# A change to a kernel

A Trainium2 kernel in raw Bass. Each change is traced through the code before it is run; then its result is given, and at the end why.

## The inputs

From the reference program:

~~~python
D_MODEL = 1024
BATCH = 1
SEQ = 512
DEPTH = 2
DEC_BATCH = 8
DEC_SEQ = 16
PAST_LEN = 1024
CHUNK = 64
N_MIXERS = 2
N_ATTN = (DEPTH + 1) // 2
N_GMLP = DEPTH // 2
N_HEADS = 8
HEAD_DIM = D_MODEL // N_HEADS
N_KV_HEADS = 2
ROPE_FRAC_DIV = 4
ROPE_THETA = 500000.0
N_IDX_HEADS = 8
IDX_DIM = 64
TOPK_MAX = 256
Q_BLOCK = 128
O_Q = N_HEADS * HEAD_DIM
O_K = O_Q + N_KV_HEADS * HEAD_DIM
O_V = O_K + N_KV_HEADS * HEAD_DIM
O_QI = O_V + N_IDX_HEADS * IDX_DIM
O_KI = O_QI + IDX_DIM
ATTN_PROJ = O_KI + N_IDX_HEADS
D_GM = D_MODEL
GM_GROUPS = 8
GM_CHUNK = 128
D_FF = 2816
CONV_W = 3
PLE_DIM = 256
EPS = 1e-6
NEG_INF = -1e30
kernel_name = 'hybrid_dsa_gmlp_streaming_step'
_drawn_inputs = setup_inputs
def setup_inputs(seed: int = 0) -> dict:
    key = jax.random.key(seed)
    ks = jax.random.split(key, 32)
    f32 = jnp.float32
    def nrm(k, shape, scale):
        return jax.random.normal(k, shape, f32) * scale
    def gain(k, shape):
        return 1.0 + 0.05 * jax.random.normal(k, shape, f32)
    return {
        'x_prompt': nrm(ks[0], (BATCH, SEQ, D_MODEL), 1.0),
        'x_sample': nrm(ks[1], (DEC_BATCH, DEC_SEQ, D_MODEL), 1.0),
        'cache_k': nrm(ks[2], (N_ATTN, DEC_BATCH, PAST_LEN, N_KV_HEADS, HEAD_DIM), 1.0),
        'cache_v': nrm(ks[3], (N_ATTN, DEC_BATCH, PAST_LEN, N_KV_HEADS, HEAD_DIM), 1.0),
        'cache_kidx': nrm(ks[4], (N_ATTN, DEC_BATCH, PAST_LEN, IDX_DIM), 1.0),
        'state_ffn_conv': nrm(ks[5], (DEPTH, DEC_BATCH, CONV_W - 1, 2 * D_FF), 1.0),
        'p_prompt': nrm(ks[6], (DEPTH, BATCH, SEQ, PLE_DIM), 1.0),
        'p_sample': nrm(ks[7], (DEPTH, DEC_BATCH, DEC_SEQ, PLE_DIM), 1.0),
        'norm_mix': gain(ks[8], (DEPTH, D_MODEL)),
        'attn_w_in': nrm(ks[9], (N_ATTN, D_MODEL, ATTN_PROJ), D_MODEL ** -0.5),
        'attn_q_norm': gain(ks[10], (N_ATTN, HEAD_DIM)),
        'attn_k_norm': gain(ks[11], (N_ATTN, HEAD_DIM)),
        'attn_w_out': nrm(ks[12], (N_ATTN, N_HEADS * HEAD_DIM, D_MODEL), (N_HEADS * HEAD_DIM) ** -0.5),
        'gmlp_w_in': nrm(ks[13], (N_GMLP, D_MODEL, 2 * D_GM), D_MODEL ** -0.5),
        'gmlp_v_norm': gain(ks[14], (N_GMLP, D_GM)),
        'gmlp_w_spatial': nrm(ks[15], (N_GMLP, GM_GROUPS, GM_CHUNK, GM_CHUNK), GM_CHUNK ** -0.5),
        'gmlp_b_spatial': gain(ks[16], (N_GMLP, GM_GROUPS, GM_CHUNK)),
        'gmlp_w_out': nrm(ks[17], (N_GMLP, D_GM, D_MODEL), D_GM ** -0.5),
        'norm_ffn': gain(ks[18], (DEPTH, D_MODEL)),
        'ffn_w_up': nrm(ks[19], (DEPTH, D_MODEL, 2 * D_FF), D_MODEL ** -0.5),
        'ffn_conv_w': nrm(ks[20], (DEPTH, CONV_W, 2 * D_FF), CONV_W ** -0.5),
        'ffn_conv_b': nrm(ks[21], (DEPTH, 2 * D_FF), 0.01),
        'ffn_w_down': nrm(ks[22], (DEPTH, D_FF, D_MODEL), D_FF ** -0.5),
        'norm_ple': gain(ks[23], (DEPTH, D_MODEL)),
        'ple_w_gate': nrm(ks[24], (DEPTH, D_MODEL, D_MODEL), D_MODEL ** -0.5),
        'ple_w_proj': nrm(ks[25], (DEPTH, PLE_DIM, D_MODEL), PLE_DIM ** -0.5),
    }
def setup_inputs(seed=0):
    import zlib
    import numpy as np
    out = dict(_drawn_inputs(seed))
    spreads = {}
    factors = {'attn_q_norm': 6.177, 'ffn_conv_b': 6.374, 'norm_ple': 5.291, 'gmlp_b_spatial': 2.678}
    for name, (base, spread) in spreads.items():
        noise = np.random.default_rng([zlib.crc32(name.encode()), seed]).standard_normal(out[name].shape)
        drawn = base * np.exp(spread * noise) if base else spread * noise
        out[name] = __import__('jax').numpy.asarray(drawn.astype(out[name].dtype))
    for name, factor in factors.items():
        out[name] = (out[name] * factor).astype(out[name].dtype)
    return out
~~~

## The kernel

This version passes the check below. Parts that the changes do not touch are left out, as marked.

~~~python
from contextlib import ExitStack
import concourse.bass as bass
from concourse import mybir
F32, F32R, BF16 = mybir.dt.float32, mybir.dt.float32r, mybir.dt.bfloat16
ACT = mybir.ActivationFunctionType
ALU = mybir.AluOpType
AX = mybir.AxisListType.X
P = 128
D = 1024
KC = D // P
TP, NB, TQ = 512, 8, 16
TS = NB * TQ
T = TP + TS
TT = T // P
PAST = 1024
KEYS = PAST + TQ
H, G, R = 8, 2, 4
HI = 8
DI = 64
FF = 2816
FC = FF // P
PARTS = (8, 8, 6)
PC = 2
WU = 256
# ... lines 25 to 27 left out
NEG = -1e30
TAKEN = -3e38
TOPK_P, TOPK_S = 128, 256
ZQ, ZK, ZV, ZQI, ZKI, ZW, ZEND = 0, 1024, 1280, 1536, 2048, 2112, 2120
PADW = 2 + TP + NB * (2 + TQ) + 16
CW = TP + NB * (2 + TQ)
def counts(keys):
    return {k: n + 1 for n, k in enumerate(keys)}
# ... lines 36 to 44 left out
PH = phases()
UNITS = [(name, i, k) for name, ks in PH for i, k in enumerate(ks)]
# ... lines 47 to 54 stand in the diff
for _k, _w in zip(UNITS, WIDTH):
    OFFSET.append(OFFSET[-1] + P * _k[2] * _w)
OPERANDS = ["mix0", "attn", "ffn0", "ple0", "mix1", "gate", "ffn1", "ple1"]
NORMS = ["mix0", "ffn0", "ple0", "mix1", "ffn1", "ple1"]
def bass_hybrid_step(nc, weights, xT_in, pT_in, gains_in, qkgain_in, rope_in, ident_in, onehot_in, qeq_in,
                     keyT_in, val_in, kidxT_in, pastT_in, convw_in, vgain_in, spat_in, spat_s_in, sbias_in,
                     yT_out, k_out, v_out, ki_out, gv_out, conv_out):
    with ExitStack() as ctx:
        def sb(name, shape, dt=F32, stack=ctx):
            return stack.enter_context(nc.sbuf_tensor(name, shape, dt))
        def sem(name):
            return ctx.enter_context(nc.semaphore(name))
        xT = sb("xT", [P, KC, T])
        w_raw = [sb(f"w_raw{i}", [P, KC * WU]) for i in range(2)]
        square = sb("square", [P, 2, T])
# ... lines 70 to 72 left out
        ident = sb("ident", [P, P])
# ... lines 74 to 85 left out
        vtok = sb("vtok", [P, TT, G * P], F32, at)
        qiT = sb("qiT", [P, HI // 2, TP], F32, at)
        q_smp = sb("q_smp", [P, NB, H * TQ], F32, at)
        qi_blk = sb("qi_blk", [P, NB, P], F32, at)
        kiT = sb("kiT", [P, T], F32, at)
        wi = sb("wi", [P, TT, HI], F32, at)
        pj = ExitStack()
# ... lines 93 to 96 left out
        z = [sb(f"z{i}", [P, TT, WU], F32, pj) for i in range(2)]
        zs = sb("zs", [P, TT, WU], F32, pj)
        z_ki = sb("z_ki", [P, T], F32, pj)
# ... lines 100 to 112 stand in the diff
        probs = [sb(f"probs{i}", [P, KEYS], F32, ad) for i in range(2)]
        probsT = [sb(f"probsT{i}", [P, 9, P], F32, ad) for i in range(2)]
# ... lines 115 to 121 stand in the diff
        guess = sb("guess", [P, 2], mybir.dt.int32, ad)
        ad.close()
# ... lines 124 to 157 left out
        def w_hi(u):
            return slots_hi[u >= BASE["attn_out"]][u % 2]
        def w_lo(u):
            return slots_lo[u >= BASE["attn_out"]][u % 2]
        psum = ctx.enter_context(nc.psum_tensor("psum", [P, 8, 512], F32))
        flat = psum[:, :, :].rearrange("p b c -> p (b c)")
# ... lines 164 to 169 stand in the diff
        by_dve = [u for u in range(NU) if u not in by_act and u not in by_proj]
        off_part = [sum(PARTS[:q]) for q in range(len(PARTS))]
        up_unit = {(l, off_part[q] + i): FIRST[f"up{l}{q}"] + i
# ... lines 173 to 179 stand in the diff
        op_keys = [(s, n) for s in OPERANDS for n in range(KC)]
        op_hi, n_op_hi = sem("op_hi"), counts(op_keys)
# ... lines 182 to 188 left out
        s_const = sem("s_const")
        s_const_pool = sem("s_const_pool")
        col_sum, n_col_sum = sem("col_sum"), counts(["mix0", "mix1"])
        col_ms, n_col_ms = sem("col_ms"), counts(["mix0", "mix1"])
        col_rms, n_col_rms = sem("col_rms"), counts(["mix0", "mix1"])
        col_inv, n_col_inv = sem("col_inv"), counts(["mix0", "mix1"])
        row_norms = [s for s in NORMS if s != "mix0"]
# ... lines 196 to 209 stand in the diff
        summed_heads, n_summed_heads = sem("summed_heads"), counts(range(n_pi))
        s_kidx = [sem("s_kidx0"), sem("s_kidx1")]
        kidx_new, n_kidx_new = sem("kidx_new"), counts(range(NB))
        s_attc = sem("s_attc")
        pool_zero, n_pool_zero = sem("pool_zero"), counts(["w_sel"])
        w_rows_ready, n_w_rows_ready = sem("w_rows_ready"), counts([0])
        w_rows_turned, n_w_rows_turned = sem("w_rows_turned"), counts([0])
        w_sel_ready, n_w_sel_ready = sem("w_sel_ready"), counts([0])
        sel_done, n_sel_done = sem("sel_done"), counts(range(NB))
# ... lines 219 to 221 left out
        NA = len(att)
        NPA = NA - NB
# ... lines 224 to 271 left out
        def seqs(ap):
            return ap.rearrange("p (b q) -> p b q", b=NB)
        def f32(ap):
            return ap.bitcast(F32)
        def padded(ap, n):
            return ap[:, TP:TP + n * (TQ + 2)].rearrange("p (i e) -> p i e", e=TQ + 2)[:, :, 0:2]
        def chunks(width, size=512):
            return [(c, min(size, width - c)) for c in range(0, width, size)]
# ... lines 280 to 291 stand in the diff
            sp.dma_start(xT[:, 0:2, :], xT_in[:, 0:2, :]).then_inc(s_x[0], 16)
            load_unit(0)
            for i in range(1, 4):
                sp.dma_start(xT[:, 2 * i:2 * i + 2, :], xT_in[:, 2 * i:2 * i + 2, :]).then_inc(s_x[i], 16)
            sp.dma_start(ident[:, :], ident_in).then_inc(s_const, 16)
            sp.dma_start(rope[:, :, :], rope_in).then_inc(s_const, 16)
            sp.dma_start(qkgain[:, :, :], qkgain_in).then_inc(s_const, 16)
            load_unit(1)
            sp.dma_start(convw[:, :, :, :], convw_in).then_inc(s_const, 16)
            sp.dma_start(pastT[:, :, :], pastT_in[:, 0]).then_inc(s_past, 16)
# ... lines 302 to 304 left out
            sp.dma_start(onehot[:, :], onehot_in).then_inc(s_attc, 16)
            sp.dma_start(qeq[:, :], qeq_in).then_inc(s_attc, 16)
# ... lines 307 to 324 left out
            for l in range(2):
# ... lines 326 to 329 left out
                for u in range(done, first_ple):
# ... lines 331 to 334 left out
                    name, i, _ = UNITS[u - 1]
# ... lines 336 to 343 left out
                sp.wait_ge(h_lo, n_h_lo[l, FC - 1])
                sp.wait_ge(tail, n_tail[l, FC - 1])
                sp.dma_start(p_raw[:, :, :], pT_in[:, l]).then_inc(s_p, 16)
# ... lines 347 to 349 left out
            for n in range(KC):
                sp.wait_ge(x_ready, n_x_ready["out", n])
                sp.dma_start(yT_out[:, n, :], xT[:, n, :]).then_inc(s_y, 16)
            sp.wait_ge(s_y, 16 * KC)
        def attention_pe(pe):
            after_projection(pe)
            def sel(b):
                pe.wait_ge(relu_ready, n_relu_ready[n_pi + 3 * b + 2])
                for c, (k0, w) in enumerate(chunks(KEYS)):
                    last = pe.matmul(psum[:, 4 + c, 0:w], w_sel[:, P * b:P * b + P], probs[b % 2][:, k0:k0 + w],
# ... lines 360 to 385 stand in the diff
                if kind == "p":
                    if s >= 3:
                        pe.wait_ge(exp_done, n_exp_done[s - 3])
                    else:
                        pe.wait_ge(relu_ready, len(n_relu_ready))
# ... lines 391 to 453 left out
        def _(pe):
# ... lines 455 to 460 left out
                    pe.wait_ge(free_dve, n_free_dve[u - 1, j])
            def product_b(u, hi, lo, split, ready=None):
# ... lines 463 to 469 stand in the diff
                        if ready and j == 0:
                            ready(k)
# ... lines 472 to 477 left out
                    extra(u, j)
            def product_a(u, hi, lo, ready=None):
# ... lines 480 to 486 stand in the diff
                        out = psum[:, 2 * j + t % 4 // 2, WU * (t % 2):WU * (t % 2) + w]
                        for k in range(KC):
                            if ready and t == 0:
                                ready(k)
# ... lines 491 to 502 stand in the diff
                        for i in range(2):
                            last = pe.matmul(psum[0:WKI, i, 0:T // 2], w[:, k, :], x[:, k, i * T // 2:(i + 1) * T // 2],
# ... lines 505 to 508 left out
                pe.wait_ge(free_act, n_free_act[u, 0])
                for t in range(TT):
                    last = pe.transpose(psum[:, 2, WKI * t:WKI * t + WKI], z_ki[0:WKI, P * t:P * t + P],
                                        ident[0:WKI, 0:WKI])
                last.then_inc(product, 1)
# ... lines 514 to 520 stand in the diff
                        free(u, c)
                    else:
# ... lines 523 to 536 left out
            def col_stats(norm):
                pe.wait_ge(summed, n_summed[norm, KC - 1])
                for t in range(TT):
                    last = pe.matmul(psum[:, 5, t:t + 1], square_sum[:, P * t:P * t + P], ones[:, 0:1],
                                     start=True, stop=True)
                last.then_inc(col_sum, 1)
            def turn(i):
# ... lines 544 to 558 stand in the diff
                    if i == 0:
                        pe.wait_ge(s_const, 16 * 5)
                        pe.wait_ge(s_const_pool, 2)
# ... lines 562 to 567 stand in the diff
                if name in ("up00", "up10") and i == 0 and j == 0:
                    row_stats(f"ffn{name[2]}")
                if name == "gmlp_u":
                    n = 2 * i + j
                    if n >= 1:
                        mix(n - 1)
                    if n == KC - 1:
                        mix(n)
# ... lines 576 to 615 left out
                    product_b(FIRST[f"ple{l}"] + 1 + i, a_hi, a_lo, T // 2, operand(f"ple{l}") if i == 0 else None)
        def attention_act(act, split_hi):
# ... lines 618 to 635 stand in the diff
                   .then_inc(relu_ready, 1)
            act.wait_ge(sel_done, len(n_sel_done))
            act.wait_ge(score_min, n_score_min[0])
            act.activation(score_s[:, :], flat[:, 2048:2048 + KEYS], ACT.Identity, bias=found[:, 0:1]).then_inc(score_taken, 1)
            def turn_out_probs(s):
# ... lines 641 to 644 left out
                if kind == "p":
                    w = a + 1
                    src = psum[:, 3 + s % 3, 0:P * w].rearrange("p (i r) -> p i r", r=P)
                    act.activation(probsT[s % 2][:, 0:w, :], src, ACT.Copy).then_inc(pt_taken, 1)
                else:
                    act.activation(probsT[s % 2][:, 0:8, :], flat[:, 1536:2560].rearrange("p (i r) -> p i r", r=P), ACT.Copy)
                    act.activation(probsT[s % 2][0:TQ, 8, :], flat[0:TQ, 2560:2688], ACT.Copy).then_inc(pt_taken, 1)
# ... lines 652 to 724 left out
        def _(act):
# ... lines 726 to 737 left out
            def square_x(norm, n):
# ... lines 739 to 741 left out
                act.activation(square[:, k % 2, :], xT[:, n, :], ACT.Square).then_inc(squared, 1)
            def root_row(norm):
                act.wait_ge(row_sum, n_row_sum[norm])
                act.activation(rms[:, :].rearrange("p (a t) -> p a t", a=2), psum[:, 6:8, 0:T // 2], ACT.Sqrt,
                               bias=eps[:, 0:1], scale=1.0 / D).then_inc(row_rms, 1)
# ... lines 747 to 755 left out
            for n in range(KC):
                square_x("mix0", n)
# ... lines 758 to 763 stand in the diff
                if i == 0:
                    root_col("mix0")
# ... lines 766 to 774 stand in the diff
                    turn_out(i - 1)
                    act.wait_ge(product, n_product[i, 1])
                    for t in range(TT):
                        last = act.activation(dst[:, t, 0:WKI], psum[:, 2, WKI * t:WKI * t + WKI], ACT.Copy,
                                              scale=rcol[:, 4, t:t + 1])
                    last.then_inc(free_act, 1)
                    return
                for j, tiles in enumerate((range(4), (4,))):
                    act.wait_ge(product, n_product[i, j])
                    for t in tiles:
                        last = act.activation(dst[:, t, :],
# ... lines 786 to 808 stand in the diff
                            last = act.activation(qi_blk[a:a + DI, :, c:c + TQ], seqs(src[a:a + DI, TP:T]), ACT.Copy)
                    else:
                        last = act.activation(kiT[:, :], src, ACT.Copy)
                    last.then_inc(turned_out, 1)
            for i in range(9):
                project(i)
                if i >= 1 and i != KI:
# ... lines 816 to 822 stand in the diff
                split_hi(FIRST["attn_out"] + i + 1)
# ... lines 824 to 826 left out
            act.wait_ge(product, n_product[LAST["attn_out"], 1])
# ... lines 828 to 890 left out
        def padded18(ap):
# ... lines 892 to 898 stand in the diff
                last = dve.tensor_tensor(w_rows[:, 64 * par:64 * par + 64].rearrange("p (h q) -> p h q", q=TQ),
                                         qeq[:, :].unsqueeze(1).broadcast_to([P, 4, TQ]),
# ... lines 901 to 914 stand in the diff
                link(dve.tensor_scalar(guess[:, 1:2], found[:, 1:2], TOPK_S - 0.5, float(1 << bit), ALU.is_lt, ALU.mult))
# ... lines 916 to 918 left out
            def hide_samples():
# ... lines 920 to 924 left out
                link(dve.tensor_scalar(found[:, 3:4], found[:, 2:3], -1.0, float(TOPK_S), ALU.mult, ALU.add))
                link(dve.scalar_tensor_tensor(out=found_eq, in0=found_rank[:, :], scalar=found[:, 3:4], in1=found_eq,
# ... lines 927 to 954 stand in the diff
            def inverse_sum(s):
                dve.wait_ge(exp_done, n_exp_done[s])
                dve.reciprocal(stat[:, 3, s:s + 1], stat[:, 2, s:s + 1]).then_inc(sum_inverse, 1)
            def row_max(s):
                if s:
                    inverse_sum(s - 1)
                kind, a, h = att[s]
                src = psum[:, s % 3, 0:P * (a + 1)] if kind == "p" else flat[:, 0:KEYS]
                dve.wait_ge(logits, n_logits[s])
# ... lines 964 to 989 stand in the diff
                row_max(s)
                if s == NPA + 1:
# ... lines 992 to 994 left out
        def _(dve):
            links = [0]
            def link(ins):
                links[0] += 1
                ins.then_inc(chain, 1)
                dve.wait_ge(chain, links[0])
            def split_lo(u):
                if u >= NU:
                    return
                n = (OFFSET[u + 1] - OFFSET[u]) // P
                dve.wait_ge(w_hi_ready, n_w_hi_ready[u])
                dve.tensor_tensor(w_lo(u)[:, 0:n], w_raw[u % 2][:, 0:n], f32(w_hi(u)[:, 0:n]), ALU.subtract)\
                   .then_inc(w_lo_ready, 1)
# ... lines 1008 to 1029 left out
            def rotate(zz, heads, width, half, tab, copies=1):
# ... lines 1031 to 1037 left out
                dve.tensor_tensor(tmp[1], x2, sin, ALU.mult)
                dve.tensor_tensor(tmp[2], x2, cos, ALU.mult)
# ... lines 1040 to 1048 stand in the diff
                if i == V:
# ... lines 1050 to 1056 stand in the diff
                    dve.tensor_reduce(hstat[:, 0, :], sh, AX, ALU.add).then_inc(head_sum, 1)
# ... lines 1058 to 1065 stand in the diff
                    link(dve.tensor_scalar(wi[:, :, :], zz[:, :, DI:DI + HI], float(HI) ** -0.5, None, ALU.mult))
                    link(rotate(zz, 1, DI, 8, 32))
# ... lines 1068 to 1075 stand in the diff
                dve.wait_ge(product, n_product[u, j])
                xn = halves(xT[:, n, :])
                dve.tensor_tensor(xn, bank2(j, T // 2), xn, ALU.add).then_inc(free_dve, 1)
# ... lines 1079 to 1191 left out
        def keep_tail(pool, l, c):
            if l and c == 0:
                pool.wait_ge(s_tails, 16)
            for j in range(2):
                pool.wait_ge(free_dve, n_free_dve[up_unit[l, c], j])
                ins = pool.tensor_copy(tails[:, j * FC + c, :].rearrange("p (i e) -> p i e", e=2),
# ... lines 1198 to 1208 left out
        def _(pool):
            pool.memset(ones[:, :], 1.0).then_inc(s_const_pool, 1)
            pool.memset(eps[:, :], EPS).then_inc(s_const_pool, 1)
            pool.memset(qi_blk[:, :, :], 0.0).then_inc(s_const_pool, 1)
            def add_squares(norm):
                for n in range(KC):
# ... lines 1215 to 1218 left out
                    if n == 0:
# ... lines 1220 to 1225 left out
                        ins = pool.tensor_copy(square_sum[:, :], square[:, k % 2, :])
                    else:
# ... lines 1228 to 1243 stand in the diff
                if b >= 2:
                    pool.wait_ge(idx_ready, n_idx_ready[n_pi + 3 * (b - 2) + 2])
                pool.tensor_copy(kidx_b[b % 2][:, PAST:KEYS], kiT[:, TP + TQ * b:TP + TQ * b + TQ]).then_inc(kidx_new, 1)
            pool.wait_ge(idx_ready, len(n_idx_ready))
            for b in range(NB):
                if b >= 2:
                    pool.wait_ge(logits, n_logits[NPA + b - 2])
                pool.tensor_copy(key_b[b % 2][:, :, PAST:KEYS], kT[:, :, TP + TQ * b:TP + TQ * b + TQ]).then_inc(key_new, 1)
            add_squares("ffn0")
            for l in range(2):
# ... lines 1254 to 1263 left out
                for c in range(FC):
                    if c >= 2:
                        pool.wait_ge(conv_done, n_conv_done[l, c - 2, 1])
                    for j in range(2):
                        ch = j * FC + c
                        ins = pool.tensor_copy(conv_in[c % 2][j][:, TP + 2:TP + 2 + NB * (TQ + 2)]
                                               .rearrange("p (b e) -> p b e", e=TQ + 2)[:, :, 0:2],
                                               pastT[:, ch, :].rearrange("p (b e) -> p b e", e=2))
                    ins.then_inc(pads, 1)
# ... lines 1273 to 1277 left out
                add_squares(f"ple{l}")
                if l == 0:
# ... lines 1280 to 1286 stand in the diff
    import concourse.bacc as _bacc
    from concourse import mybir as _mybir
# ... lines 1289 to 1324 left out
    for half, r in ((16, 32), (8, 16)):
# ... lines 1326 to 1384 left out
~~~

## The check

Each version is built for the chip and then run in the instruction-level simulator with its race detector on. The run must end, and the outputs must be finite and agree with the reference within bounds. A version can fail by a data race, a semaphore race, a deadlock, NaN or inf, wrong values, a read of memory that it has not written, or a refusal by the build. The simulator fills memory that was never written with NaN and refuses most reads of bytes that still belong to an earlier tile. The race detector takes semaphore waits and drains, with what follows from them, as order. Queue order serves between TensorE's matmuls and transposes, except in the row-tile case below; on another engine it does not order a compute instruction's write after an earlier compute instruction's read, whatever the distance. It also counts as data races, when nothing orders them, two engines on one PSUM bank and 32-partition quadrant, reads included; two matmuls from different row tiles of one tiling mode into one bank and quadrant; and two Pool instructions in which different Q7 cores both read or both write the same 16 partitions, the cores being counted from each operand's start partition. A wait on an engine's compute instruction covers its earlier compute instructions. Most reads of SBUF or PSUM bytes last written under another tensor's name are refused, padding included.

## Change 1, to the kernel above

~~~diff
--- before.py
+++ after.py
@@ -47,8 +47,9 @@
 BASE = {}
 for _n, (_name, _i, _k) in enumerate(UNITS):
     BASE.setdefault(_name, _n)
-QK, QI, KI, V = 4, 5, 7, 8
-ZSTART = [ZQ, ZQ + WU, ZQ + 2 * WU, ZQ + 3 * WU, ZK, ZQI, ZQI + WU, ZKI, ZV]
+KI, Q, KU, V = 2, 3, 7, 8
+ZSTART = [ZQI, ZQI + WU, ZKI, ZQ, ZQ + WU, ZQ + 2 * WU, ZQ + 3 * WU, ZK, ZV]
+FIRST_IDX = 4
 WKI = ZEND - ZKI
 WIDTH = [D if k == PC else WKI if (name, i) == ("qkv", KI) else WU for name, i, k in UNITS]
 OFFSET = [0]
@@ -100,13 +101,15 @@
         rope = sb("rope", [P, TT, 48], F32, pj)
         qkgain = sb("qkgain", [P, 2, P], F32, pj)
         hstat = sb("hstat", [P, 3, TT * 2], F32, pj)
+        score_p = [None] + [sb(f"score_p{j}", [P, (j + 1) * P], F32, pj) for j in range(1, 4)]
+        relu_p = [sb(f"relu_p{i}", [P, TP], F32, pj) for i in range(2)]
+        best = sb("best", [P, 4, 8], F32, pj)
         pj.close()
         ad = ExitStack()
         key_b = [sb(f"key_b{i}", [P, G, KEYS], F32, ad) for i in range(2)]
         val_b = [sb(f"val_b{i}", [P, 9, G * P], F32, ad) for i in range(2)]
         kidx_b = [key_b[0][:, i, :] for i in range(2)]
         score_s = sb("score_s", [P, KEYS], F32, ad)
-        score_p = [None] + [sb(f"score_p{j}", [P, (j + 1) * P], F32, ad) for j in range(1, 4)]
         bias_s = sb("bias_s", [P, KEYS], BF16, ad)
         bias_p = [sb(f"bias_p{j}", [P, (j + 1) * P], BF16, ad) for j in range(4)]
         onehot = sb("onehot", [P, NB * P], BF16, ad)
@@ -115,7 +118,6 @@
         qeq = sb("qeq", [P, TQ], F32, ad)
         w_rows = sb("w_rows", [P, P], F32, ad)
         w_sel = sb("w_sel", [P, NB * (P + TQ)], F32, ad)
-        best = sb("best", [P, 4, 8], F32, ad)
         stat = sb("stat", [P, 4, 40], F32, ad)
         found = sb("found", [P, 8], F32, ad)
         found_rank = sb("found_rank", [P, KEYS], F32, ad)
@@ -164,6 +166,7 @@
         NU = len(UNITS)
         FIRST = {name: BASE[name] for name, _ in PH}
         LAST = {name: BASE[name] + len(ks) - 1 for name, ks in PH}
+        by_pool = list(range(2, LAST["qkv"] + 1))
         by_proj = [u for u, (name, _, k) in enumerate(UNITS) if k == PC]
         parts_of = [KC if u in by_proj else 2 for u in range(NU)]
         by_act = [u for u, (name, _, _) in enumerate(UNITS) if name in ("qkv", "gmlp_v")]
@@ -173,7 +176,8 @@
                    for l in range(2) for q, n in enumerate(PARTS) for i in range(n)}
         w_loaded = [sem("w_loaded0"), sem("w_loaded1")]
         w_hi_ready, n_w_hi_ready = sem("w_hi_ready"), counts(range(NU))
-        w_lo_ready, n_w_lo_ready = sem("w_lo_ready"), counts(range(NU))
+        w_lo_ready, n_w_lo_ready = sem("w_lo_ready"), counts([u for u in range(NU) if u not in by_pool])
+        w_lo_pool, n_w_lo_pool = sem("w_lo_pool"), counts(by_pool)
         product, n_product = sem("product"), counts([(u, j) for u in range(NU) for j in range(parts_of[u])])
         free_act, n_free_act = sem("free_act"), counts([(u, j) for u in by_act for j in range(2)])
         free_dve, n_free_dve = sem("free_dve"), counts([(u, j) for u in by_dve for j in range(2)])
@@ -196,14 +200,15 @@
         row_sum, n_row_sum = sem("row_sum"), counts(row_norms)
         row_rms, n_row_rms = sem("row_rms"), counts(row_norms)
         chain = sem("dve_chain")
-        head_sum, n_head_sum = sem("head_sum"), counts(range(5))
-        head_rms, n_head_rms = sem("head_rms"), counts(range(5))
+        head_sum, n_head_sum = sem("head_sum"), counts(range(Q, V))
+        head_rms, n_head_rms = sem("head_rms"), counts(range(Q, V))
         z_done, n_z_done = sem("z_done"), counts(range(V))
-        turned, n_turned = sem("turned"), counts([(i, e) for i in range(V) for e in range(2 if i < KI else 1)])
+        turned, n_turned = sem("turned"), counts([(i, e) for i in range(V) for e in range(1 if i == KI else 2)])
         turned_out, n_turned_out = sem("turned_out"), counts(list(n_turned))
-        s_kvout = sem("s_kvout")
+        s_kout = sem("s_kout")
+        s_vout = sem("s_vout")
         s_kiout = sem("s_kiout")
-        idx_items = [("p", j, h) for j in (1, 2, 3) for h in range(HI)] + [("s", b, c) for b in range(NB) for c in range(3)]
+        idx_items = [("p", j, h) for j in (3, 2, 1) for h in range(HI)] + [("s", b, c) for b in range(NB) for c in range(3)]
         n_pi = 3 * HI
         idx_ready, n_idx_ready = sem("idx_ready"), counts(range(len(idx_items)))
         relu_ready, n_relu_ready = sem("relu_ready"), counts(range(len(idx_items)))
@@ -280,12 +285,17 @@
         def after_projection(eng):
             eng.wait_ge(free_act, n_free_act[LAST["qkv"], 1])
             eng.wait_ge(turned_out, len(n_turned_out))
-            eng.wait_ge(s_kiout, 32)
+            eng.wait_ge(s_kout, 32)
+        def lower_part(eng, u):
+            if u in by_pool:
+                eng.wait_ge(w_lo_pool, n_w_lo_pool[u])
+            else:
+                eng.wait_ge(w_lo_ready, n_w_lo_ready[u])
         @block.sync
         def _(sp):
             def load_unit(u):
                 if u >= 2:
-                    sp.wait_ge(w_lo_ready, n_w_lo_ready[u - 2])
+                    lower_part(sp, u - 2)
                 n = OFFSET[u + 1] - OFFSET[u]
                 sp.dma_start(w_raw[u % 2][:, 0:n // P],
                              weights[OFFSET[u]:OFFSET[u + 1]].rearrange("(p c) -> p c", p=P)).then_inc(w_loaded[u % 2], 16)
@@ -360,26 +370,22 @@
                                      start=(b == 0), stop=(b == NB - 1))
                 last.then_inc(sel_done, 1)
             for n, (kind, a, c) in enumerate(idx_items):
-                if n >= 4:
-                    pe.wait_ge(relu_ready, n_relu_ready[n - 4])
                 if kind == "p":
-                    half = DI * (c % 2)
-                    pe.matmul(psum[:, n % 4, 0:P * (a + 1)], qiT[half:half + DI, c // 2, P * a:P * a + P],
-                              kiT[half:half + DI, 0:P * (a + 1)], start=True, stop=True).then_inc(idx_ready, 1)
-                    if n == 8:
-                        pe.wait_ge(w_rows_ready, n_w_rows_ready[0])
-                        pe.transpose(psum[:, 7, 0:P], w_rows[:, :], ident[:, :]).then_inc(w_rows_turned, 1)
-                else:
-                    if c == 0:
-                        pe.wait_ge(s_kidx[a % 2], 16 * (a // 2 + 1))
-                        pe.wait_ge(kidx_new, n_kidx_new[a])
-                    k0, w = chunks(KEYS)[c]
-                    pe.matmul(psum[:, n % 4, 0:w], qi_blk[:, a, :], kidx_b[a % 2][:, k0:k0 + w],
-                              start=True, stop=True).then_inc(idx_ready, 1)
-                    if c == 2 and a >= 1:
-                        if a == 1:
-                            pe.wait_ge(w_sel_ready, n_w_sel_ready[0])
-                        sel(a - 1)
+                    continue
+                pe.wait_ge(relu_ready, n_relu_ready[max(n - 4, n_pi - 1)])
+                if c == 0:
+                    pe.wait_ge(s_kidx[a % 2], 16 * (a // 2 + 1))
+                    pe.wait_ge(kidx_new, n_kidx_new[a])
+                k0, w = chunks(KEYS)[c]
+                pe.matmul(psum[:, n % 4, 0:w], qi_blk[:, a, :], kidx_b[a % 2][:, k0:k0 + w],
+                          start=True, stop=True).then_inc(idx_ready, 1)
+                if a == 0 and c == 2:
+                    pe.wait_ge(w_rows_ready, n_w_rows_ready[0])
+                    pe.transpose(psum[:, 7, 0:P], w_rows[:, :], ident[:, :]).then_inc(w_rows_turned, 1)
+                if c == 2 and a >= 1:
+                    if a == 1:
+                        pe.wait_ge(w_sel_ready, n_w_sel_ready[0])
+                    sel(a - 1)
             sel(NB - 1)
             def scores(s):
                 kind, a, h = att[s]
@@ -463,7 +469,7 @@
                 K = UNITS[u][2]
                 wh = w_hi(u)[:, 0:K * WU].rearrange("p (k c) -> p k c", k=K)
                 wl = w_lo(u)[:, 0:K * WU].rearrange("p (k c) -> p k c", k=K)
-                pe.wait_ge(w_lo_ready, n_w_lo_ready[u])
+                lower_part(pe, u)
                 for j in range(2):
                     free(u, j)
                     for k in range(K):
@@ -480,7 +486,7 @@
                 w = WIDTH[u]
                 wh = w_hi(u)[:, 0:KC * w].rearrange("p (k c) -> p k c", k=KC)
                 wl = w_lo(u)[:, 0:KC * w].rearrange("p (k c) -> p k c", k=KC)
-                pe.wait_ge(w_lo_ready, n_w_lo_ready[u])
+                lower_part(pe, u)
                 for j, tiles in enumerate((range(4), (4,))):
                     free(u, j)
                     for t in tiles:
@@ -491,12 +497,14 @@
                             for n, (x, ww) in enumerate(((hi, wh), (hi, wl), (lo, wh))):
                                 last = pe.matmul(out, x[:, k, P * t:P * t + P], ww[:, k, :],
                                                  start=(k == 0 and n == 0), stop=(k == KC - 1 and n == 2))
+                        if t < 3:
+                            prompt_index(u, t)
                     last.then_inc(product, 1)
                     extra(u, j)
             def product_ki(u, hi, lo):
                 wh = w_hi(u)[:, 0:KC * WKI].rearrange("p (k c) -> p k c", k=KC)
                 wl = w_lo(u)[:, 0:KC * WKI].rearrange("p (k c) -> p k c", k=KC)
-                pe.wait_ge(w_lo_ready, n_w_lo_ready[u])
+                lower_part(pe, u)
                 free(u, 0)
                 for k in range(KC):
                     for n, (w, x) in enumerate(((wh, hi), (wh, lo), (wl, hi))):
@@ -514,7 +522,7 @@
             def product_proj(u, l):
                 wh = w_hi(u)[:, 0:PC * D].rearrange("p (k c) -> p k c", k=PC)
                 wl = w_lo(u)[:, 0:PC * D].rearrange("p (k c) -> p k c", k=PC)
-                pe.wait_ge(w_lo_ready, n_w_lo_ready[u])
+                lower_part(pe, u)
                 pe.wait_ge(p_lo_ready, n_p_lo_ready[l])
                 for c in range(KC):
                     if c < 2:
@@ -544,15 +552,27 @@
                 pe.wait_ge(z_done, n_z_done[i])
                 if i == 0:
                     pe.wait_ge(col_ms, n_col_ms["mix0"])
-                for e in range(2 if i < KI else 1):
+                for e in range(1 if i == KI else 2):
                     prev = list(n_turned).index((i, e)) - 2
                     if prev >= 0:
                         pe.wait_ge(turned_out, n_turned_out[list(n_turned)[prev]])
                     slot = list(n_turned).index((i, e)) % 2
                     for t in range(TT):
-                        last = pe.transpose(flat[:, 2048 + 1024 * slot + P * t:2048 + 1024 * slot + P * t + P],
+                        last = pe.transpose(flat[:, 2048 + T * slot + P * t:2048 + T * slot + P * t + P],
                                             z[i % 2][:, t, P * e:P * e + P], ident[:, :])
                     last.then_inc(turned, 1)
+            def prompt_index(u, m):
+                n = 5 * (u - FIRST_IDX) + m
+                if u > LAST["qkv"] or n < 0 or n >= n_pi:
+                    return
+                _, a, c = idx_items[n]
+                half = DI * (c % 2)
+                if n:
+                    pe.wait_ge(relu_ready, n_relu_ready[n - 1])
+                else:
+                    pe.wait_ge(turned_out, n_turned_out[KI, 0])
+                pe.matmul(psum[:, 7, 0:P * (a + 1)], qiT[half:half + DI, c // 2, P * a:P * a + P],
+                          kiT[half:half + DI, 0:P * (a + 1)], start=True, stop=True).then_inc(idx_ready, 1)
             def extra(u, j):
                 name, i, _ = UNITS[u]
                 if name == "qkv" and j == 0:
@@ -562,6 +582,8 @@
                         col_stats("mix0")
                     else:
                         turn(i - 1)
+                if name == "qkv" and i != KI:
+                    prompt_index(u, 3 + j)
                 if name == "gmlp_v" and i == 0 and j == 0:
                     col_stats("mix1")
                     row_stats("mix1")
@@ -618,18 +640,9 @@
             after_projection(act)
             for n, (kind, a, c) in enumerate(idx_items):
                 if kind == "p":
-                    act.wait_ge(idx_ready, n_idx_ready[n])
-                    if n >= 2:
-                        act.wait_ge(summed_heads, n_summed_heads[n - 2])
-                    w = P * (a + 1)
-                    act.activation(probs[n % 2][:, 0:w], psum[:, n % 4, 0:w], ACT.Relu, scale=DI ** -0.5)\
-                       .then_inc(relu_ready, 1)
                     continue
-                if c == 0:
-                    if a < 2:
-                        act.wait_ge(summed_heads, len(n_summed_heads))
-                    else:
-                        act.wait_ge(sel_done, n_sel_done[a - 2])
+                if c == 0 and a >= 2:
+                    act.wait_ge(sel_done, n_sel_done[a - 2])
                 act.wait_ge(idx_ready, n_idx_ready[n])
                 k0, w = chunks(KEYS)[c]
                 act.activation(probs[a % 2][:, k0:k0 + w], psum[:, n % 4, 0:w], ACT.Relu, scale=DI ** -0.5)\
@@ -758,6 +771,17 @@
             act.wait_ge(s_const_pool, 3)
             act.wait_ge(s_const, 16 * 4)
             act.activation(ident_b[:, :], ident[:, :], ACT.Copy).then_inc(s_const, 16)
+            def prompt_relu(i, ms):
+                for m in ms:
+                    n = 5 * (i - FIRST_IDX) + m
+                    if n < 0 or n >= n_pi:
+                        continue
+                    _, a, c = idx_items[n]
+                    act.wait_ge(idx_ready, n_idx_ready[n])
+                    if n >= 2:
+                        act.wait_ge(summed_heads, n_summed_heads[n - 2])
+                    act.activation(relu_p[n % 2][:, 0:P * (a + 1)], psum[:, 7, 0:P * (a + 1)], ACT.Relu,
+                                   scale=DI ** -0.5).then_inc(relu_ready, 1)
             def project(i):
                 if i < 8:
                     split_hi(i + 1)
@@ -766,9 +790,10 @@
                     act.wait_ge(col_inv, n_col_inv["mix0"])
                 dst = vtok if i == V else z[i % 2]
                 if 2 <= i < V:
-                    act.wait_ge(turned, n_turned[i - 2, 1])
-                if i == QK + 2:
-                    act.wait_ge(s_kvout, 32)
+                    act.wait_ge(turned, n_turned[i - 2, 0 if i - 2 == KI else 1])
+                if i == KI + 2:
+                    act.wait_ge(s_kiout, 32)
+                prompt_relu(i, range(3))
                 if i == KI:
                     act.wait_ge(product, n_product[i, 0])
                     act.activation(halves(z_ki[0:WKI, :]), psum[0:WKI, 0:2, 0:T // 2], ACT.Copy).then_inc(free_act, 1)
@@ -786,23 +811,24 @@
                                               psum[:, 2 * j + t % 4 // 2, WU * (t % 2):WU * (t % 2) + WU],
                                               ACT.Copy, scale=rcol[:, 4, t:t + 1])
                     last.then_inc(free_act, 1)
-                if i < 5:
+                    prompt_relu(i, [3 + j])
+                if Q <= i < V:
                     act.wait_ge(head_sum, n_head_sum[i])
                     act.activation(hstat[:, 1, :], hstat[:, 0, :], ACT.Sqrt, bias=eps[:, 0:1], scale=1.0 / P)\
                        .then_inc(head_rms, 1)
             def turn_out(i):
-                for e in range(2 if i < KI else 1):
+                for e in range(1 if i == KI else 2):
                     act.wait_ge(turned, n_turned[i, e])
-                    o = 2048 + 1024 * (list(n_turned).index((i, e)) % 2)
+                    o = 2048 + T * (list(n_turned).index((i, e)) % 2)
                     src = flat[:, o:o + T]
-                    if i < 4:
-                        h = 2 * i + e
+                    if Q <= i < KU:
+                        h = 2 * (i - Q) + e
                         act.activation(qT[:, h, 0:TP], src[:, 0:TP], ACT.Copy, scale=SCALE)
                         last = act.activation(q_smp[:, :, TQ * h:TQ * h + TQ], seqs(src[:, TP:T]), ACT.Copy, scale=SCALE)
-                    elif i == QK:
+                    elif i == KU:
                         last = act.activation(kT[:, e, :], src, ACT.Copy)
                     elif i < KI:
-                        pair = 2 * (i - QI) + e
+                        pair = 2 * i + e
                         act.activation(qiT[:, pair, :], src[:, 0:TP], ACT.Copy)
                         for half in range(2):
                             a, c = DI * half, DI * half + TQ * pair
@@ -816,7 +842,7 @@
                     turn_out(i - 1)
             attention_act(act, split_hi)
             act.wait_ge(out_taken, len(n_out_taken))
-            act.wait_ge(s_kvout, 64)
+            act.wait_ge(s_vout, 32)
             for n in range(KC):
                 operand_hi("attn", n, a_hi, qT[:, n, :])
             for i in range(4):
@@ -892,7 +918,7 @@
             return ap[:, 2 + TP:2 + TP + NB * (TQ + 2)].rearrange("p (b e) -> p b e", e=TQ + 2)[:, :, 2:2 + TQ]
         def padded16(ap):
             return ap[:, TP + 2 - 2:TP + NB * (TQ + 2)].rearrange("p (b e) -> p b e", e=TQ + 2)[:, :, 2:TQ + 2]
-        def attention_dve(dve, link, split_lo):
+        def attention_dve(dve, link, split_lo, find, mark):
             after_projection(dve)
             dve.wait_ge(s_attc, 32)
             for par in range(2):
@@ -901,14 +927,6 @@
                                          wi[:, TT - 1, :].rearrange("p (h e) -> p e h", e=2)[:, par, :].unsqueeze(2).broadcast_to([P, 4, TQ]),
                                          ALU.mult)
             last.then_inc(w_rows_ready, 1)
-            def find(tiles):
-                for j in tiles:
-                    last = dve.max(best[:, j, :], score_p[j][:, :])
-                link(last)
-            def mark(tiles):
-                for j in tiles:
-                    last = dve.match_replace(score_p[j][:, :], best[:, j, :], score_p[j][:, :], TAKEN)
-                link(last)
             def next_bit(bit):
                 link(dve.tensor_scalar(bias_s[:, :], score_s[:, :], f32(guess[:, 0:1]), 0.0, ALU.is_ge, ALU.add,
                                        accum_out=found[:, 1:2]))
@@ -927,28 +945,10 @@
                                               op0=ALU.is_le, op1=ALU.mult))
                 link(dve.tensor_tensor(found_eq, found_eq, bias_s[:, :], ALU.add))
                 dve.tensor_scalar(bias_s[:, :], found_eq, 0.5, NEG, ALU.is_lt, ALU.mult).then_inc(bias_ready, 1)
-            for n in range(n_pi):
-                _, j, h = idx_items[n]
-                dve.wait_ge(relu_ready, n_relu_ready[n])
-                w = P * (j + 1)
-                src, acc, wcol = probs[n % 2][:, 0:w], score_p[j][:, :], wi[:, j, h:h + 1]
-                if h == 0:
-                    ins = dve.tensor_scalar(acc, src, wcol, None, ALU.mult)
-                else:
-                    dve.wait_ge(summed_heads, n_summed_heads[n - 1])
-                    ins = dve.scalar_tensor_tensor(out=acc, in0=src, scalar=wcol, in1=acc, op0=ALU.mult, op1=ALU.add)
-                ins.then_inc(summed_heads, 1)
-                if n == 9:
-                    dve.wait_ge(w_rows_turned, n_w_rows_turned[0])
-                    dve.wait_ge(pool_zero, n_pool_zero["w_sel"])
-                    dve.tensor_copy(w_sel[:, :].rearrange("p (b e) -> p b e", e=P + TQ)[:, :, 0:TQ],
-                                    seqs(psum[:, 7, 0:P])).then_inc(w_sel_ready, 1)
-                if h == HI - 1:
-                    dve.wait_ge(summed_heads, n_summed_heads[n])
-                    link(dve.memset(score_p[j][0:64, P * j + 64:P * j + P], NEG))
-                if j > 1:
-                    find([1])
-                    mark([1])
+            dve.wait_ge(w_rows_turned, n_w_rows_turned[0])
+            dve.wait_ge(pool_zero, n_pool_zero["w_sel"])
+            dve.tensor_copy(w_sel[:, :].rearrange("p (b e) -> p b e", e=P + TQ)[:, :, 0:TQ],
+                            seqs(psum[:, 7, 0:P])).then_inc(w_sel_ready, 1)
             def hide(j):
                 link(dve.tensor_scalar(bias_p[j][:, :], score_p[j][:, :], TAKEN / 2, NEG, ALU.is_gt, ALU.mult))
                 dve.memset(bias_p[j][0:64, P * j + 64:P * j + P], NEG).then_inc(bias_ready, 1)
@@ -964,26 +964,26 @@
                 dve.tensor_reduce(stat[:, 1, s:s + 1], src, AX, ALU.max, negate=True).then_inc(neg_max, 1)
             link(dve.memset(bias_p[0][:, :], 0.0))
             dve.memset(bias_p[0][0:64, 64:P], NEG).then_inc(bias_ready, 1)
-            hide(1)
+            found_eq = square[:, :, :].rearrange("p a t -> p (a t)")[:, 0:KEYS]
+            early = KU - FIRST_IDX + 4
             R_P = TOPK_P // 8
-            found_eq = square[:, :, :].rearrange("p a t -> p (a t)")[:, 0:KEYS]
             for r in range(R_P):
-                if r == 5:
+                tiles = [1, 2, 3] if r < R_P - early else [1, 2]
+                find(tiles)
+                mark(tiles)
+                if r == R_P - early + 1:
                     dve.wait_ge(sel_done, len(n_sel_done))
                     dve.tensor_reduce(found[:, 0:1], flat[:, 2048:2048 + KEYS], AX, ALU.min, negate=True)\
                        .then_inc(score_min, 1)
                     link(dve.memset(guess[:, 0:1], 1 << 30))
-                find([2, 3])
-                if r >= R_P - H:
-                    row_max(2 * (r - R_P + H))
-                mark([2, 3])
-                if r >= R_P - H:
-                    row_max(2 * (r - R_P + H) + 1)
+                if r >= R_P - 4:
+                    row_max(r - R_P + 4)
+            hide(1)
             hide(2)
             hide(3)
             for n, bit in enumerate(range(30, -1, -1)):
-                if n % 2 == 0:
-                    row_max(2 * H + n // 2)
+                if 4 + n < NPA:
+                    row_max(4 + n)
                 next_bit(bit)
             hide_samples()
             for s in range(NPA, NA):
@@ -1040,9 +1040,37 @@
                 link(dve.tensor_tensor(tmp[3], x1, sin, ALU.mult))
                 dve.tensor_tensor(x1, tmp[0], tmp[1], ALU.subtract)
                 return dve.tensor_tensor(x2, tmp[2], tmp[3], ALU.add)
+            def find(tiles):
+                for j in tiles:
+                    last = dve.max(best[:, j, :], score_p[j][:, :])
+                link(last)
+            def mark(tiles):
+                for j in tiles:
+                    last = dve.match_replace(score_p[j][:, :], best[:, j, :], score_p[j][:, :], TAKEN)
+                link(last)
+            def sum_heads(n):
+                _, j, h = idx_items[n]
+                dve.wait_ge(relu_ready, n_relu_ready[n])
+                w = P * (j + 1)
+                src, acc, wcol = relu_p[n % 2][:, 0:w], score_p[j][:, :], wi[:, j, h:h + 1]
+                if h == 0:
+                    ins = dve.tensor_scalar(acc, src, wcol, None, ALU.mult)
+                else:
+                    dve.wait_ge(summed_heads, n_summed_heads[n - 1])
+                    ins = dve.scalar_tensor_tensor(out=acc, in0=src, scalar=wcol, in1=acc, op0=ALU.mult, op1=ALU.add)
+                ins.then_inc(summed_heads, 1)
+                if h == HI - 1:
+                    dve.wait_ge(summed_heads, n_summed_heads[n])
+                    link(dve.memset(score_p[j][0:64, P * j + 64:P * j + P], NEG))
             def project(i):
-                if i < 8:
-                    split_lo(i + 1)
+                if i == 0:
+                    split_lo(1)
+                for n in range(5 * (i - FIRST_IDX), min(5 * (i - FIRST_IDX) + 5, n_pi)):
+                    if n >= 0:
+                        sum_heads(n)
+                    if i == V:
+                        find([3])
+                        mark([3])
                 if i == 0:
                     dve.wait_ge(s_const, 16 * 4)
                     inverse_col("mix0")
@@ -1050,7 +1078,7 @@
                     return
                 dve.wait_ge(free_act, n_free_act[i, 1])
                 zz = z[i % 2]
-                if i < 5:
+                if Q <= i:
                     zh = zz[:, :, :].rearrange("p t (h d) -> p (t h) d", d=P)
                     sh = zs[:, :, :].rearrange("p t (h d) -> p (t h) d", d=P)
                     link(dve.tensor_tensor(sh, zh, zh, ALU.mult))
@@ -1058,8 +1086,11 @@
                     dve.wait_ge(head_rms, n_head_rms[i])
                     link(dve.reciprocal(hstat[:, 2, :], hstat[:, 1, :]))
                     link(dve.tensor_tensor(sh, zh, hstat[:, 2, :].unsqueeze(2).broadcast_to([P, 2 * TT, P]), ALU.mult))
-                    link(dve.tensor_tensor(zh, sh, qkgain[:, i // 4, :].unsqueeze(1).broadcast_to([P, 2 * TT, P]), ALU.mult))
+                    link(dve.tensor_tensor(zh, sh, qkgain[:, i // KU, :].unsqueeze(1).broadcast_to([P, 2 * TT, P]), ALU.mult))
                     rotate(zz, 2, P, 16, 0).then_inc(z_done, 1)
+                    if i > FIRST_IDX:
+                        find([3])
+                        mark([3])
                 elif i < KI:
                     rotate(zz, 4, DI, 8, 32).then_inc(z_done, 1)
                 else:
@@ -1068,8 +1099,8 @@
                     dve.tensor_copy(zz[:, :, DI:2 * DI], zz[:, :, 0:DI]).then_inc(z_done, 1)
             for i in range(9):
                 project(i)
-            attention_dve(dve, link, split_lo)
-            dve.wait_ge(s_kvout, 64)
+            attention_dve(dve, link, split_lo, find, mark)
+            dve.wait_ge(s_vout, 32)
             for n in range(KC):
                 operand_lo("attn", n, a_hi, a_lo, qT[:, n, :])
             def add_product(u, j, n):
@@ -1228,16 +1259,22 @@
                         ins = pool.tensor_tensor(square_sum[:, :], square_sum[:, :], square[:, k % 2, :], ALU.add)
                     ins.then_inc(summed, 1)
             add_squares("mix0")
-            pool.wait_ge(z_done, n_z_done[4])
-            cols = "p t (g d) -> p t g d"
-            pool.dma_start(k_out[0:TP].rearrange("(t p) c -> p t c", p=P), z[0][:, 0:4, :]).then_inc(s_kvout, 16)
-            pool.dma_start(k_out[TP:T], z[0][:, 4, :]).then_inc(s_kvout, 16)
-            pool.wait_ge(z_done, n_z_done[KI])
-            pool.dma_start(ki_out[0:TP].rearrange("(t p) c -> p t c", p=P), z[KI % 2][:, 0:4, 0:DI]).then_inc(s_kiout, 16)
-            pool.dma_start(ki_out[TP:T], z[KI % 2][:, 4, 0:DI]).then_inc(s_kiout, 16)
+            for u in by_pool:
+                n = (OFFSET[u + 1] - OFFSET[u]) // P
+                pool.wait_ge(w_hi_ready, n_w_hi_ready[u])
+                pool.tensor_tensor(w_lo(u)[:, 0:n], w_raw[u % 2][:, 0:n], f32(w_hi(u)[:, 0:n]), ALU.subtract)\
+                    .then_inc(w_lo_pool, 1)
+                if u == KI + 2:
+                    pool.wait_ge(z_done, n_z_done[KI])
+                    pool.dma_start(ki_out[0:TP].rearrange("(t p) c -> p t c", p=P), z[KI % 2][:, 0:4, 0:DI])\
+                        .then_inc(s_kiout, 16)
+                    pool.dma_start(ki_out[TP:T], z[KI % 2][:, 4, 0:DI]).then_inc(s_kiout, 16)
+            pool.wait_ge(z_done, n_z_done[KU])
+            pool.dma_start(k_out[0:TP].rearrange("(t p) c -> p t c", p=P), z[KU % 2][:, 0:4, :]).then_inc(s_kout, 16)
+            pool.dma_start(k_out[TP:T], z[KU % 2][:, 4, :]).then_inc(s_kout, 16)
             pool.wait_ge(free_act, n_free_act[V, 1])
-            pool.dma_start(v_out[0:TP].rearrange("(t p) c -> p t c", p=P), vtok[:, 0:4, :]).then_inc(s_kvout, 16)
-            pool.dma_start(v_out[TP:T], vtok[:, 4, :]).then_inc(s_kvout, 16)
+            pool.dma_start(v_out[0:TP].rearrange("(t p) c -> p t c", p=P), vtok[:, 0:4, :]).then_inc(s_vout, 16)
+            pool.dma_start(v_out[TP:T], vtok[:, 4, :]).then_inc(s_vout, 16)
             after_projection(pool)
             pool.memset(w_sel[:, :], 0.0).then_inc(pool_zero, 1)
             for b in range(NB):
@@ -1280,7 +1317,8 @@
                     add_squares("mix1")
             pool.wait_ge(s_tails, 32)
             pool.wait_ge(s_gv, 16)
-            pool.wait_ge(s_kvout, 64)
+            pool.wait_ge(s_kout, 32)
+            pool.wait_ge(s_vout, 32)
             pool.wait_ge(s_kiout, 32)
 def kernel(**inputs):
     import numpy as np
~~~

### Trace

1. The hunks in order.
- Constants: the qkv units become qi (0, 1), KI=2, q (3 to 6), KU=7, V=8; `FIRST_IDX = 4`.
- `score_p`, `best` move from stack `ad` to `pj`; `relu_p` (2 × 2048 B) is new in `pj`.
- `by_pool` = units 2 to 8; new semaphore `w_lo_pool`; `w_lo_ready` loses those keys.
- `head_sum`, `head_rms` keyed 3 to 7; `turned` has one item for KI, two otherwise; `s_kvout` splits into `s_kout`, `s_vout`; prompt items run j = 3, 2, 1.
- `after_projection` waits on `s_kout`; `lower_part` picks the semaphore in SP and four PE products.
- `attention_pe`: prompt matmuls leave; the `w_rows` transpose into bank 7 moves to a=0, c=2.
- `product_a` and `extra` call `prompt_index`, writing bank 7.
- `turn` and `turn_out`: slot stride in `flat` goes from 1024 to `T` = 640.
- ACT: `prompt_relu` reads bank 7 into `relu_p`; unit indices renumbered.
- DVE: `sum_heads`, `find`, `mark` move into the projection; top-k rounds rescheduled.
- Pool: lower parts of units 2 to 8; output DMAs reordered; final waits.

2. Slot geometry. A bank holds 512 fp32 columns of `flat`, so bank 4 is 2048 to 2559, bank 5 is 2560 to 3071, bank 6 is 3072 to 3583. With stride 1024 slot 0 lay in banks 4 and 5 and slot 1 (3072 to 3711) in banks 6 and 7. With `2048 + T * slot`, slot 0 is 2048 to 2687: t=0..3 in bank 4, t=4 in bank 5. Slot 1 is 2688 to 3327: t=0..2 in bank 5, t=3..4 in bank 6. The bytes are disjoint, but bank 5 belongs to both slots on all 128 partitions. The Trainium skill, page "PSUM — Partial Sum Buffer", states that two engines on one bank and quadrant collide even at disjoint columns. Is every PE write to one slot ordered against ACT's read of the other?

3. Items of `turned`: (0,0) index 0 slot 0, (0,1) index 1 slot 1, (1,0) index 2 slot 0, (1,1) index 3 slot 1, (2,0) index 4 slot 0, (3,0) index 5 slot 1. PE guards a write with `prev = list(n_turned).index((i, e)) - 2` and `pe.wait_ge(turned_out, ...)`, the earlier user of the same slot only.

4. First trip. `turn(0)` is issued in `extra(1, 0)`, ahead of the matmul that increments `product[1,1]`. ACT runs `turn_out(0)` after `project(1)`, which has `act.wait_ge(product, n_product[i, j])` for j=1. That wait covers both items of `turn(0)`, so ACT's read of (0,0) follows PE's write of (0,1). This pair is closed.

5. Second trip. ACT reads item (0,1) with `act.activation(qiT[:, pair, :], src[:, 0:TP], ACT.Copy)`, columns 2688 to 3199, banks 5 and 6, and raises `turned_out` to 2 afterwards. PE's item (1,0) writes columns 2560 to 2687 at t=4, bank 5. The waits PE has passed by then:
- `turned_out >= 1`, which covers ACT up to the last copy of (0,0);
- `z_done[1]`, from DVE after `free_act[1,1]`, which ACT raises inside `project(1)`, before `turn_out(0)`;
- `lower_part(pe, 2)`, resting on `w_hi_ready[2]`, raised by `split_hi(2)` at the top of `project(1)`;
- `free(2, 0)`, whose printed sibling waits on unit `u - 1`, again inside `project(1)`.
None reaches ACT's read of (0,1). The call of `turn(1)` from `product_ki` lies in lines left out, so a trip printed in full is traced next.

6. Middle trip, through `product_a`. `turn(4)` is issued in `extra(5, 0)`; items (3,1) index 6, (4,0) index 7 slot 1, (4,1) index 8 slot 0. Take `turn(5)` in `extra(6, 0)`: (5,0) is index 9, slot 1, waits for `turned_out` of index 7, and writes t=0 at 2688, bank 5. ACT reads index 8 in `turn_out(4)`: `seqs(src[:, TP:T])` is columns 2560 to 2687, bank 5. PE does carry prompt waits here: `prompt_index(6, 1)` has n=11 and waits `relu_ready[10]`. ACT issues relu 10 in `project(6)`, after `turn_out(4)`, which follows `project(5)`. That wait covers the read, so the suspicion closes for this trip, and likewise for units 5 to 8.

7. Trips before the prompt waits begin. `turn(2)`, item (2,0), index 4, slot 0, is issued in `extra(3, 0)`; it waits `turned_out` of index 2 and `z_done[2]`. DVE raises `z_done[2]` after `free_act[2,1]`, which ACT raises after `turn_out(1)` inside the KI branch. Covered. Inside that branch ACT calls `turn_out(i - 1)` after waiting only `product[2,0]` and `turned[1,0]`. It reads (1,0) in bank 5 through `seqs(src[a:a + DI, TP:T])`, while PE goes on to (1,1), guarded by `turned_out >= 2` alone, and writes 2688 to 3071. `product[2,0]` rides on a matmul, and no `turn` is printed ahead of those matmuls. So two unordered PE-write and ACT-read pairs stand on bank 5: step 5 and this one.

8. Bank 7. `prompt_index` n waits `relu_ready[n - 1]` before overwriting; n=0 waits `turned_out[KI, 0]`, which also covers `qiT` and `kiT`. Slot 1 ends at 3327, short of bank 7 at 3584. Alternating row halves of `qiT` are separated by the same relu wait. The later `w_rows` transpose follows `relu_ready[23]`. Ordered.

9. `relu_p[n % 2]`: ACT waits `summed_heads[n - 2]` before writing, DVE waits `relu_ready[n]` before reading. Units 4 to 8 give n = 0..4, 5..9, 10..14, 15..19, 20..23, matching `counts` on all three engines.

10. Cycles. PE n=0 needs `turn_out(2)`, run after ACT's `project(3)`, which needs no product of a unit after 3. ACT's `project(4)` needs `s_kiout >= 32`; Pool issues those DMAs at u=4 after `w_hi_ready[4]`, raised at the top of `project(3)`, and `z_done[2]`. No loop appears.

11. Top-k rounds. `find([3])` runs at i=5, 6, 7 and four times at V, seven in all; `early` = 7 − 4 + 4 = 7; tile 3 then gets 16 − 7 = 9 more. Tile 3 is complete at n=7, before the first `find` at the end of `project(5)`. The count is 16 for each tile.

12. `score_p` and `best` are read after `pj.close()`. The printed `ad` tensors total 73,480 B; the printed `pj` tensors ahead of `score_p` total 20,024 B, plus lines 93 to 96, which are left out. Overlap and the SBUF total (growth 8,832 B in `pj`) cannot be formed. The Pool subtract has SBUF operands only, each core on its own partitions, so it is legal.

13. Weighing. The bank 5 pairs of steps 5 and 7 lack a semaphore path on any schedule and arise at units 1 and 2, long before `ad` is written. An overlap under `score_p` is only possible and comes later; a refusal for space would come first but is not supported by printed lines. The forecast is a PSUM bank conflict between the transposes of `turn(1)` and ACT's copies in `turn_out`.

Verdict before the run: it fails with a data race (chance of passing: 6 in 100).

### Result

The version failed with a data race.

~~~text
PsumBankConflict: PSUM bank conflict (core 0): PE WRITE(psum) and the earlier Activation READ(psum) both use PSUM bank 5, partitions 0-31, and nothing orders them: the earlier instruction is Activation instruction #36 and engine PE is only synchronized with Activation instructions through #35.
Prior Instruction I-11892 : ACT Activation wait:S[turned]>=2 out=[dt.float32@qiT_set+512:[[2048, 128], [1, 512]]] in=[dt.float32@psum_set+2688:[[4096, 128], [1, 512]], 0, 1, 0] func=ActivationFunctionType.Copy 
Current Instruction I-714 :  PE Matmult out=[dt.float32@psum_set+2560:[[4096, 128], [1, 128]]] in=[dt.float32@ident_set:[[128, 128], [1, 128]], dt.float32@z1_set+1024:[[1280, 128], [1, 128]]] start_tensor_calc=True stop_tensor_calc=True is_transpose=True tile_size=(128, 128) tile_position=(0, 0)  update:S[turned]++1
~~~

## Trying a fix

Step 5 found it: Activation #36 (I-11892) reads item (0,1) at 2688, PE's I-714 writes item (1,0) at 2560 from `z1`, and PE is synchronized only through #35. Step 7's pair inside one `turn` needs closing too.

~~~diff
--- before.py
+++ after.py
@@ -554,6 +554,6 @@
                     pe.wait_ge(col_ms, n_col_ms["mix0"])
                 for e in range(1 if i == KI else 2):
-                    prev = list(n_turned).index((i, e)) - 2
-                    if prev >= 0:
+                    prev = list(n_turned).index((i, e)) - 1
+                    if e == 0 and prev >= 0:
                         pe.wait_ge(turned_out, n_turned_out[list(n_turned)[prev]])
                     slot = list(n_turned).index((i, e)) % 2
@@ -819,5 +819,5 @@
             def turn_out(i):
                 for e in range(1 if i == KI else 2):
-                    act.wait_ge(turned, n_turned[i, e])
+                    act.wait_ge(turned, n_turned[i, 0 if i == KI else 1])
                     o = 2048 + T * (list(n_turned).index((i, e)) % 2)
                     src = flat[:, o:o + T]
~~~

Each `turn` now starts after every copy of the turn before, and `turn_out` reads only after its whole turn is written, so bank 5 is ordered both ways. Item e=1 needs no wait, so `turn_out(0)` behind `product[1,1]` causes no deadlock. The placing of `score_p`, `relu_p` and `best` against the `ad` tensors, which rests on left-out lines, is the main remaining risk. Chance of passing: 77 in 100.

The patched version passed the check.

The pass confirms the wait on the preceding turn. The second hunk, run only together with the first, has no proof of its own, though step 7's pair calls for it by the code. It was not run on a chip. The patch cures the fault; it gives up, in `turn(1)` alone, the overlap of ACT's copy of the first item with PE's write of the second. For every other turn `project` already waits, before `turn_out`, for a `product` raised after the whole `turn`. The `score_p` risk did not appear.

## Why change 1 failed

The deciding rule is in the message and in the Trainium skill, "PSUM — Partial Sum Buffer": two engines on one bank and quadrant collide even at disjoint columns. Before the change the stride of 1024 kept the two slots in separate banks, so a wait for the earlier user of the same slot was enough.

By that page a chip would raise `PSUM_COLLISION` and could read wrong data where the two overlap in time (not run on a chip).

The trace in hindsight. Step 5 decided it, on the geometry of step 2. Steps 5 and 7 rested on the left-out call of `turn(1)` in `product_ki` and, for step 5, the body of `free`; the message settles that gap for the reported pair. The second pair, in step 7, was not reported; the patched version orders it by having ACT wait for the whole turn. The doubts of step 12 are settled in the simulator: the build succeeded, and the patched version, which leaves the placing of `score_p` and `best` alone, passed.

To carry over. When the stride or offset of alternating PSUM slots changes, map each slot's columns to 512-column fp32 banks. If two slots share a bank in the same 32-partition quadrant, check that each PE write to one is ordered, before or after, against each read of the other by another engine, and not only against the reads of its own slot.
